# A change to a kernel

A Trainium2 kernel in raw Bass. Each change is traced through the code before it is run; then its result is given, and at the end why.

## The inputs

From the reference program:

~~~python
D_MODEL = 1024
BATCH = 1
SEQ = 128
DEPTH = 2
DEC_BATCH = 1
DEC_SEQ = 256
PAST_LEN = 128
GRID_W = 64
EPS = 1e-6
ATT_HEADS = 8
ATT_KV_HEADS = 2
HEAD_DIM = 64
ATT_GROUP = ATT_HEADS // ATT_KV_HEADS
ATT_W = ATT_HEADS * HEAD_DIM
KV_W = ATT_KV_HEADS * HEAD_DIM
ATT_COLS = ATT_W + 2 * KV_W
WINDOW = 128
BLK = 128
ROPE_BASE = 10000.0
RW_HEADS = 4
RW_HD = 64
RW_W = RW_HEADS * RW_HD
RW_W_RANK = 32
RW_A_RANK = 32
RW_G_RANK = 64
RW_COLS = 3 * RW_W + RW_W_RANK + RW_A_RANK + RW_G_RANK
RW_DECAY_SCALE = 0.606531
RW_GN_EPS = 64e-5
SSD_HEADS = 4
SSD_HD = 64
SSD_W = SSD_HEADS * SSD_HD
SSD_GROUPS = 2
SSD_STATE = 64
SSD_CONV_K = 3
SSD_CONV_DIM = SSD_W + 2 * SSD_GROUPS * SSD_STATE
SSD_CHUNK = 128
SSD_COLS = SSD_W + SSD_CONV_DIM + SSD_HEADS
IN_COLS = ATT_COLS + RW_COLS + SSD_COLS
MIX_W = ATT_W + RW_W + SSD_W
N_EXPERTS = 16
N_GROUPS = 4
EXP_PER_GROUP = N_EXPERTS // N_GROUPS
TOP_K = 2
D_FF = 256
MOE_BLK = 128
kernel_name = 'hybrid_diffusion_prefix_trunk_step'
~~~

The reference program's inputs, by name, type and shape:

~~~text
x_prompt: float32 [1, 128, 1024]
x_sample: float32 [1, 256, 1024]
cache_k: float32 [1, 2, 128, 2, 64]
cache_v: float32 [1, 2, 128, 2, 64]
state_rwkv: float32 [1, 2, 2, 4, 64, 64]
state_ssd: float32 [1, 2, 2, 4, 64, 64]
c: float32 [1, 1024]
c_ctx: float32 [1024]
w_mod: float32 [2, 1024, 6144]
b_mod: float32 [2, 6144]
norm1_w: float32 [2, 1024]
norm2_w: float32 [2, 1024]
w_in: float32 [2, 1024, 2436]
w_out: float32 [2, 1024, 1024]
q_norm_w: float32 [2, 64]
k_norm_w: float32 [2, 64]
attn_sink: float32 [2, 8]
rw_mu: float32 [2, 2, 896]
rw_w0: float32 [2, 2, 256]
rw_w_up: float32 [2, 2, 32, 256]
rw_a0: float32 [2, 2, 256]
rw_a_up: float32 [2, 2, 32, 256]
rw_g_up: float32 [2, 64, 256]
rw_k_k: float32 [2, 256]
rw_k_a: float32 [2, 256]
rw_r_k: float32 [2, 4, 64]
rw_ln_w: float32 [2, 256]
rw_ln_b: float32 [2, 256]
ssd_conv_w: float32 [2, 3, 512]
ssd_conv_b: float32 [2, 512]
ssd_dt_bias: float32 [2, 2, 4]
ssd_a_log: float32 [2, 2, 4]
ssd_d: float32 [2, 4]
ssd_norm_w: float32 [2, 256]
router_w: float32 [1024, 16]
router_bias: float32 [16]
exp_gate: float32 [2, 16, 1024, 256]
exp_up: float32 [2, 16, 1024, 256]
exp_down: float32 [2, 16, 256, 1024]
~~~

## The kernel

This version passes the check below. Parts that the changes do not touch are left out, as marked.

~~~python
import concourse.bass as bass
from concourse import mybir
from contextlib import ExitStack
DEPTH = 2
P = 128
D = 1024
KT = D // P
TILES = 3
COL = [0, P + 1, 2 * P + 1]
W = 3 * P + 1
LAT = COL[1]
TILE_COLUMNS = [(0, LAT), (LAT, COL[2]), (COL[2], W)]
SEGMENTS = [(0, 0, P), (1, LAT, W)]
# ... lines 14 to 17 left out
UQ, UK, UV, UR, URK, URV, ULORA, UZ, UX, UB, UC, UDT = 0, 4, 5, 6, 8, 10, 12, 13, 15, 17, 18, 19
# ... lines 19 to 21 left out
DT_ROWS = 64
# ... lines 23 to 40 left out
MOD_PLACES = ["start", "norm1", "sc0", "sc2", "pv1", "pv2", "rw", "rw2", "rw3", "ssd", "gate", "norm2", "rows", "held", "tail"]
MOD_AT = {(0, "start"): 1, (0, "norm1"): 3, (0, "sc0"): 1, (0, "sc2"): 1, (0, "pv1"): 1, (0, "pv2"): 1,
          (0, "rw"): 1, (0, "rw2"): 1, (0, "rw3"): 1, (0, "ssd"): 1, (0, "gate"): 1, (0, "norm2"): 1, (0, "tail"): 1,
          (1, "norm1"): 1, (1, "sc0"): 1, (1, "sc2"): 1, (1, "pv1"): 1, (1, "pv2"): 1, (1, "rw"): 1,
          (1, "rw3"): 1, (1, "ssd"): 1, (1, "gate"): 1}
# ... lines 46 to 73 left out
RW_BATCHES = [(0, 0), (0, 1), (1, 0), (2, 1), (2, 0), (1, 1)]
RW_STEPS = ["power1", "power2", "power3", "power4", "transpose", "cross0", "merge0", "cross1", "merge1"]
CHUNK = 64
CHUNKS = 2 * TILES
CONTEXT_STEPS = 2
def chunk_of(q, d):
    if q < CONTEXT_STEPS:
        return q if d == 0 else 1 - q
    return q if d == 0 else 7 - q
def batch_of(q, d):
    return RW_BATCHES.index((chunk_of(q, d) // 2, d))
def recurrence(q):
    out = [("values", q)]
    if q != 0:
        out.append(("carry", q))
    out += [("solve", q), ("state", q), ("output", q)]
    return out[:-2] + out[-1:] if q == CHUNKS - 1 else out
# ... lines 91 to 104 stand in the diff
    behind = {0: [], 2: [("factors", 0), ("factors", 1)] + recurrence(0) + recurrence(1),
              4: [("factors", 2), ("factors", 3)] + recurrence(2) + recurrence(3)}
    for first in (0, 2, 4):
        extra = behind[first]
        for n, step in enumerate(RW_STEPS):
            out += [(step, first)] + BESIDE.get((first, step), [])
# ... lines 111 to 117 stand in the diff
        if step[0] == "carry":
            out.append(("fill", "rw3"))
    return out
RW_ORDER = rw_order()
SSD_STATES = [(0, 0), (0, 1), (1, 0), (2, 1)]
# ... lines 123 to 136 left out
CONST_COLS, CONST_N = columns([
    ("ones", 128), ("ident", 128), ("bmod0", 48), ("bmod1", 48),
    ("n1_0", 8), ("n1_1", 8), ("n2_0", 8), ("n2_1", 8), ("eps", 1), ("eps_kk", 1), ("eps_gn", 1),
    ("ident64", 64), ("before", 128), ("router", 256), ("rbias", 16), ("rank16", 16), ("rank4", 4),
# ... lines 141 to 146 left out
OUT_COLUMNS = [(0, COL[2]), (COL[2], W)]
OUT_SEGMENTS = [[(0, 0, P), (1, LAT, COL[2])], [(1, COL[2], W)]]
# ... lines 149 to 159 left out
        for step in modulation_steps(l, place):
# ... lines 161 to 193 left out
        for step, t in ATT_STEPS:
# ... lines 195 to 206 left out
        for step, b in RW_ORDER:
# ... lines 208 to 321 left out
        for step, b in HELD_STEPS:
# ... lines 323 to 354 left out
def homes_of(stream, plan):
    order_of = {key: n for n, (key, _) in enumerate(plan)}
    last, number = [None] * len(HOMES), [0] * len(HOMES)
    home, before, count, early = [], [], [], set()
# ... lines 359 to 396 left out
        last[i] = n
# ... lines 398 to 401 left out
        after = []
# ... lines 403 to 413 left out
    for l in range(DEPTH):
        first = [n for n in loads if stream[n][0][:2] == ("expert", l) and
# ... lines 416 to 425 left out
def program(nc, a):
# ... lines 427 to 431 left out
    with ctx:
        def sb(name, n):
            return ctx.enter_context(nc.sbuf_tensor("sb_" + name, [P, n], fp32))
        def sem(name):
            return ctx.enter_context(nc.semaphore(name))
# ... lines 437 to 460 left out
        AREN = 14390
# ... lines 462 to 487 left out
        rw = [arena, 0, AREN]
# ... lines 489 to 493 left out
        S = [[carve(rw, 4, 64) for _ in range(2)] for _ in range(2)]
# ... lines 495 to 518 left out
        rw2 = [arena, reuse, AREN]
        tail = [u_flat, 0, 13 * (W + 2)]
        spare = [tmp, 0, 2 * W]
        g4 = [carve(rw2, 4, 4, 64) for _ in RW_BATCHES]
# ... lines 523 to 540 left out
        le = carve(ss, 8, W)
        ce = carve(ss, 8, 2 * P)
        decay_in = carve(ss, 4, 4)
        chunk_decay = carve(ss, 2, 4)
        assert ss[1] <= step_start
        ss = [arena, rw2[1], AREN]
        x_tm = carve(ss, TILES, 3 * P)
        h_mid = carve(ss, 4, 64)
        ss = [u_flat, UDT * (W + 2), U_TILES * (W + 2)]
        dtc = carve(ss, TILES, 2, DT_ROWS)
        ss = [arena, reuse, reuse + 2 * 1024]
        xdt = carve(ss, TILES, 2, 4, 64)
        ss = [arena, reuse + 2 * 1024, reuse + 6 * 1024]
        xdd = carve(ss, 4, 4, 64)
# ... lines 555 to 586 left out
        def C(name, rows=slice(0, P)):
            lo, hi = CONST_COLS[name]
            return consts[rows, lo:hi]
# ... lines 590 to 595 left out
        def bc(ap, dim, n):
            ap = ap.unsqueeze(dim)
            shape = list(ap.shape)
            shape[dim] = n
            return ap.broadcast_to(shape)
# ... lines 601 to 628 left out
        def read(*key):
            consumer = plan[index[key]][1]
            released[consumer] += 1
            assert read_no[key] == released[consumer], key
            return psum_read[consumer]
        def taken(eng, *key):
            eng.wait_ge(psum_read[plan[index[key]][1]], read_no[key])
# ... lines 636 to 642 left out
        def skip_reads(eng, consumer, l, b):
            first, end = block_groups(l, b)
            before = reads_before(consumer, first)
# ... lines 646 to 683 left out
        powers_ready = sem("powers_ready")
        matrices_ready = sem("matrices_ready")
        powers_plus_one = sem("powers_plus_one")
        cross_left_ready = sem("cross_left_ready")
# ... lines 688 to 690 left out
        silu_ready = sem("silu_ready")
        dt_parts = sem("dt_parts")
        cs_ready = sem("cs_ready")
        lat_decay_ready = sem("lat_decay_ready")
# ... lines 695 to 700 stand in the diff
        rw_mix_ready = sem("rw_mix_ready")
        zeros_set = sem("zeros_set")
        slots_cleared = sem("slots_cleared")
        assigned_ready = sem("assigned_ready")
# ... lines 705 to 721 left out
        def tokens_at(b):
            half = slice(0, SLOT) if b < EXPERTS else slice(SLOT, 2 * SLOT)
# ... lines 724 to 737 left out
        def _(sp):
# ... lines 739 to 797 left out
                        filled(sp, *stream[last][1])
                        sp.dma_start(consts[:, MIXER_CONSTS:MIXER_CONSTS + ITEM],
                                     a["consts"][:, MIXER_CONSTS:MIXER_CONSTS + ITEM]).then_inc(mixer_consts_loaded, 16)
                    load_item(stage_of(n), n, a["weights"][l * LAYER_ITEMS + where[2]])
            for t, (lo, hi) in enumerate(TILE_COLUMNS):
# ... lines 803 to 808 stand in the diff
            filled(pool, "u", 0, 3)
            pool.dma_start(x_slots.rearrange("(b p) c -> p b c", p=SLOT),
                           bc(o_flat[0:SLOT, 0:D], 1, BLOCKS)).then_inc(slots_cleared, 16)
            pool.dma_start(y_slots[STORED * SLOT:, :].rearrange("(b p) c -> p b c", p=SLOT),
                           bc(o_flat[0:SLOT, 0:D], 1, BLOCKS - STORED)).then_inc(slots_cleared, 16)
            for l in range(DEPTH):
# ... lines 815 to 824 stand in the diff
                pool.dma_start(shaped(a["new_ssd"][l], 4, 64), state_ssd[l]).then_inc(out_written, 16)
                pool.wait_ge(slots_cleared, 32)
                pool.wait_ge(rows_ready, l + 1)
                taken(pool, "hm", l, TILES - 1, 1)
                for k in range(2):
# ... lines 830 to 868 left out
                    for k, y in enumerate((y1, y2)):
                        c = k * TILES + t
                        pool.indirect_dma_start(y[:, t, :], None, y_slots,
                                                bass.IndirectOffsetOnAxis(rows[:, c:c + 1], 0))\
                            .then_inc(y_gathered[t], 16)
# ... lines 874 to 880 stand in the diff
            def next_item():
                n = items[0]
                where = stream[n][0]
                if where[0] == "expert" and where[2] >= EXPERTS:
                    ready = more_ready[where[1]][where[2] % 2 * EXPERT_ITEMS + where[3]]
# ... lines 886 to 965 left out
            def after_u(l, step):
                if step[:4] == "lora":
                    i = int(step[4])
                    parts = [("wl", (i // 2, i % 2), 0, 32), ("al", (i // 2, i % 2), 32, 64)]
# ... lines 970 to 1004 left out
                elif step == "dt_sums":
                    bank = open_bank(pe, "dts", l)
                    taken(pe, "u", l, U_PLACE[UDT])
                    mm(bank[0:DT_ROWS, 0:W], C("places"), u[:, UDT, 1:W + 1]).then_inc(psum_filled, 1)
                elif step == "rotation":
                    for i in range(5):
                        bank = open_bank(pe, "rope", l, i)
                        pe.wait_ge(qn_ready, 5 * l + i + 1)
                        mm(bank[:, 0:2 * P], C("rot"), qn[:, i, LAT:W]).then_inc(psum_filled, 1)
# ... lines 1014 to 1094 left out
            def ssd_step(l, step, k):
# ... lines 1096 to 1109 left out
                elif step == "ssd_tokens":
                    bank = open_bank(pe, "xt", l, k)
                    pe.wait_ge(silu_ready, l + 1)
# ... lines 1113 to 1115 left out
                elif step == "ssd_scores":
                    for g, p in enumerate(HALVES):
                        bank = open_bank(pe, "gt", l, k, g)
                        mm(bank[:, 0:P], u[p, UB, 1 + COL[k]:1 + COL[k] + P],
                           u[p, UC, 1 + COL[k]:1 + COL[k] + P]).then_inc(psum_filled, 1)
                elif step == "ssd_states":
                    bank = open_bank(pe, "hst", l)
                    pe.wait_ge(xdd_ready, l + 1)
# ... lines 1124 to 1129 left out
            def products(l, b):
# ... lines 1131 to 1153 left out
            def inverse_step(l, step, b):
# ... lines 1155 to 1163 left out
                elif step[:5] == "power":
                    k = int(step[-1])
                    if k == 1:
                        pe.wait_ge(powers_ready, len(RW_BATCHES) * l + b + 2)
# ... lines 1168 to 1176 left out
                    if k > 1:
                        banks_ = [open_bank(pe, "t", l, m, k) for m in pair]
                        if k == 2:
                            pe.wait_ge(matrices_ready, len(RW_BATCHES) * l + b + 2)
# ... lines 1181 to 1183 left out
                        else:
                            pe.wait_ge(powers_plus_one, len(RW_BATCHES) * l + b + k - 1)
# ... lines 1186 to 1197 left out
                elif step[:5] == "cross":
# ... lines 1199 to 1203 left out
                    else:
                        pe.wait_ge(cross_left_ready, len(RW_BATCHES) * l + b + 2)
# ... lines 1206 to 1223 left out
            def recurrence_step(l, step, q):
# ... lines 1225 to 1241 left out
                if step == "values":
                    bank = open_bank(pe, "rv", l, q)
                    for d in range(2):
                        taken(pe, "g4", l, batches[d], 1)
                    for j in range(4):
                        for d, side in enumerate(sides):
                            p = HALVES[j % 2]
                            last = mm(bank[side, 64 * j:64 * j + 64], g4[batches[d]][side, j, 0, :],
                                      rv_tm[side, j // 2, tiles[d], p])
                    last.then_inc(psum_filled, 1)
                elif step == "carry":
                    banks_ = [open_bank(pe, "rS", l, q, half) for half in range(2)]
                    if q == CONTEXT_STEPS:
# ... lines 1255 to 1257 left out
                    for i in range(2):
                        for d, side in enumerate(sides):
                            for half, p in enumerate(HALVES):
# ... lines 1261 to 1276 left out
                elif step == "state":
                    banks_ = [open_bank(pe, "st", l, q, d) for d in range(2)]
                    taken(pe, "kbt", l, batches[1])
                    for j in range(4):
                        for d, side in enumerate(sides):
                            i, p = j // 2, HALVES[j % 2]
# ... lines 1283 to 1285 left out
                    for j in range(4):
                        for d, side in enumerate(sides):
                            i, p = j // 2, HALVES[j % 2]
# ... lines 1289 to 1292 left out
                elif step == "output":
                    banks_ = [open_bank(pe, "y", l, q, d) for d in range(2)]
                    taken(pe, "x", l, q)
                    for k, left in ((1, None), (3, x_sol)):
                        for j in range(4):
                            for d, side in enumerate(sides):
                                i, p = j // 2, HALVES[j % 2]
                                lhsT = rv_tm[side, i, tiles[d], p] if left is None else left[side, j, :]
                                last = mm(banks_[d][p, i * 64:i * 64 + 64], lhsT, g4[batches[d]][side, j, k, :],
# ... lines 1302 to 1304 left out
                    if q:
                        bank = open_bank(pe, "yS", l, q)
                        for i in range(2):
                            for d in range(2):
                                for p in HALVES:
# ... lines 1310 to 1313 left out
            def mixer_ends(l):
# ... lines 1315 to 1323 left out
                    mm(bank[:, 0:W], C("head"), sq[:, i, :]).then_inc(psum_filled, 1)
                fill(l, "ssd")
                ssd_output(l, 2)
                fill(l, "gate")
            def ssd_output(l, t):
# ... lines 1329 to 1334 stand in the diff
                    for g in range(2):
                        for hh, p in enumerate(HALVES):
                            last = mm(banks_[g][p, 0:P], xdt[:, t, d, 2 * g + hh, :], le[:, 4 * d + 2 * g + hh, c0:c1],
                                      d == 0, d == 1 and t == 0)
                        if d == 1 and t == 0:
# ... lines 1340 to 1342 left out
                for d in range(2):
                    src = shaped(Lp("sssd"), 4, 64) if t == 1 + d else h_mid
                    for g, hh in ((0, 0), (1, 1), (0, 1), (1, 0)):
                        q = HALVES[g]
                        last = mm(banks_[g][HALVES[hh], 0:P], src[q, 2 * d + hh, :],
                                  ce[q, 4 * d + 2 * g + hh, (t - 1) * P:t * P], False, d == 1)
# ... lines 1349 to 1391 left out
            def moe(l):
                rw_ = shaped(C("router"), KT, 32)
                for half, tiles in enumerate(((0, 1), (2,))):
                    bank = open_bank(pe, "lg", l, half)
                    for k in range(KT):
                        pe.wait_ge(h_ready, KT * (3 * l + 1 + half) + k + 1)
                        for t in tiles:
                            last = mm(bank[32 * t:32 * t + 32, 0:P], rw_[:, k, :], hT[:, k, COL[t]:COL[t] + P],
# ... lines 1400 to 1404 left out
                for t in range(TILES):
                    for k in range(2):
                        bank = open_bank(pe, "hm", l, t, k)
                        for i in range(4):
                            last = tr(bank[:, i * P:(i + 1) * P], hT[:, 4 * k + i, COL[t]:COL[t] + P])
# ... lines 1410 to 1513 left out
                def more(b):
# ... lines 1515 to 1523 left out
                    with pe.Else():
                        first, end = block_groups(l, b)
                        pe.wait_ge(psum_filled, first)
                        for consumer in "av":
                            pe.wait_ge(psum_read[consumer], reads_before(consumer, first))
                        pe.nop().then_inc(psum_filled, end - first)
# ... lines 1530 to 1560 left out
        def _(act):
            chain = [0]
            def link(ins):
                chain[0] += 1
                ins.then_inc(chain_a, 1)
                act.wait_ge(chain_a, chain[0])
            def f(out, in_, func, **kw):
                return nc.scalar.activation(out, in_, func, **kw)
            def roots_next():
                nc.scalar.preload_act_table_set("natural_log_exp_and_others")
            def inverse_root(out, n, eps, *key, cols=(0, W)):
                bank = filled(act, *key)
                link(f(out, bank[:, cols[0]:cols[1]], ACT.Ln, bias=C(eps), scale=1.0 / n))
                f(out, out, ACT.Exp, scale=-0.5).then_inc(read(*key), 1)
# ... lines 1575 to 1580 left out
            def fill(l, place):
                for kind, ml, c in modulation_steps(l, place):
# ... lines 1583 to 1585 left out
                    f(mod_rows[c % 2][:, 0:P], bank[:, 0:P], ACT.Copy).then_inc(read("mod", ml, c), 1)
# ... lines 1587 to 1613 left out
            def shifts(before, first, segments):
                for k in range(KT):
                    act.wait_ge(h_scaled, before + k + 1)
                    for g, lo, hi in segments:
                        last = f(hT[:, k, lo:hi], hT[:, k, lo:hi], ACT.Identity,
                                 bias=mod[:, first + k, g:g + 1])
                    last.then_inc(h_ready, 1)
            def in_projection(l):
                for c in range(U_TILES):
# ... lines 1623 to 1626 left out
                    if c % 2:
                        bank = filled(act, "u", l, c)
                        tile = U_ORDER[c]
                        f(u[:, tile, 1:W + 1], bank[:, 0:W], ACT.Copy).then_inc(read("u", l, c), 1)
# ... lines 1631 to 1642 left out
            def after_u(l, step):
                if step[:4] == "lora":
# ... lines 1645 to 1649 left out
                    if i < 2:
                        bank = filled(act, "gg", l, i)
                        f(gate_rw[:, i, :], bank[:, 0:W], ACT.Copy).then_inc(read("gg", l, i), 1)
                    if i == 3:
                        roots_next()
                elif step == "key_squares":
                    both = shaped(tmp[:, :], 2, W)
                    logarithms(both, 1, "eps_kk", [("kkn", l, i) for i in range(2)])
                    f(both, both, ACT.Exp, scale=-0.5).then_inc(kk_root_ready, 1)
                elif step == "rw_values":
                    for i in range(2):
                        bank = filled(act, "rvt", l, i)
                        f(rv_tm[:, i, :, :], shaped(bank[:, 0:3 * P], 3, P), ACT.Copy).then_inc(read("rvt", l, i), 1)
                elif step == "qk_squares":
                    logarithms(qn, 64, "eps", [("qkms", l, i) for i in range(5)])
                    for i in range(5):
                        f(qn[:, i, :], qn[:, i, :], ACT.Exp, scale=-0.5).then_inc(qk_root_ready, 1)
                    act.wait_ge(decay_arg_ready, l + 1)
                    for d in range(2):
                        incl, s = (csum, DECAY) if d == 0 else (sgw, -DECAY)
                        last = f(kb[:, 0, d, :, :], incl[:, 2 * d:2 * d + 2, :], ACT.Exp, scale=s)
                    last.then_inc(kb_exp_ready, 1)
                elif step == "v_columns":
                    bank = filled(act, "vt", l)
                    f(v_tm, shaped(bank[:, 0:3 * P], 3, P), ACT.Copy).then_inc(read("vt", l), 1)
                elif step == "dt_sums":
                    bank = filled(act, "dts", l)
                    f(u[0:DT_ROWS, UDT, 1:W + 1], bank[0:DT_ROWS, 0:W], ACT.Copy).then_inc(read("dts", l), 1)
            def attention(l):
                def exps(t):
# ... lines 1680 to 1682 left out
                    for i in range(8):
                        g, m = heads_of(t, i)
                        h = 4 * g + m
                        if i % 4 == 0:
                            act.wait_ge(shifted_ready, 2 * (TILES * l + t) + i // 4 + 1)
                            f(att_cols[:, c + 32 + i:c + 36 + i], att_cols[:, c + 24 + i:c + 28 + i], ACT.Exp)
                        if t:
                            part = filled(act, "sc", l, t, i)[:, 0:n]
                        else:
                            part = filled(act, "sc", l, 0, g)[:, m * P:(m + 1) * P]
                        last = f(probs[t % 2][:, h, 0:n], part, ACT.Exp, bias=att_cols[:, c + 8 + i:c + 9 + i],
                                 scale=64 ** -0.5, accum_out=att_cols[:, c + 16 + i:c + 17 + i])
# ... lines 1695 to 1698 left out
                def copies(t):
                    for g in range(2):
                        for b in range(key_tiles(t)):
                            if plan[index["pT", l, t, g, b]][1] == "a":
                                bank = filled(act, "pT", l, t, g, b)
                                filled(act, "pv", l, t - 1)
                                f(probsT[:, b, 4 * g:4 * g + 4, :], shaped(bank[:, :], 4, P), ACT.Copy)\
                                    .then_inc(read("pT", l, t, g, b), 1)
                    bank = filled(act, "pv", l, t)
                    f(o[:, 0:4, COL[t]:COL[t] + P], shaped(bank[:, :], 4, P), ACT.Copy)\
                        .then_inc(read("pv", l, t), 1)
                def factors(d):
                    Dd, Fd = csum[:, 2 * d:2 * d + 2, :], sgw[:, 2 * d:2 * d + 2, :]
                    incl, excl, s = (Dd, Fd, -DECAY) if d == 0 else (Fd, Dd, DECAY)
                    f(ar[:, d, :, 0, :], excl, ACT.Exp, scale=s)
                    last = f(ar[:, d, :, 1, :], incl, ACT.Exp, scale=s)
                    if d:
                        last = f(decay_half, half_total, ACT.Exp, scale=DECAY)
                    last.then_inc(ar_exp_ready, 1)
                for step, t in ATT_STEPS:
                    if step == "scores":
                        exps(t)
                        if t == 1:
                            factors(0)
                        if t != 1:
                            fill(l, f"sc{t}")
                        if t == 2:
                            ssd_steps(l)
                            act.wait_ge(conv_ready, l + 1)
                            f(u[:, UX:UDT, 1:W + 1], conv, ACT.Silu).then_inc(silu_ready, 1)
                            f(u[:, UZ:UZ + 2, 1:W + 1], u[:, UZ:UZ + 2, 1:W + 1], ACT.Silu).then_inc(z_ready, 1)
                            roots_next()
                    else:
                        copies(t)
                        if t == 0:
                            factors(1)
                        if t:
                            fill(l, f"pv{t}")
            def ssd_steps(l):
                z = dt_t[0:DT_ROWS, :]
                raw = u[0:DT_ROWS, UDT, 1:W + 1]
                b1 = Lc("dtb", 0, slice(0, DT_ROWS))
                link(f(dta[0:DT_ROWS, :], raw, ACT.Abs, bias=b1))
                f(z, raw, ACT.Relu, bias=b1)
                f(neg_a[0:DT_ROWS, 0:1], Lc("alog", 0, slice(0, DT_ROWS)), ACT.Exp)
                link(f(dta[0:DT_ROWS, :], dta[0:DT_ROWS, :], ACT.Exp, scale=-1.0))
                f(dta[0:DT_ROWS, :], dta[0:DT_ROWS, :], ACT.Ln, bias=1.0).then_inc(dt_parts, 1)
            def rwkv_step(l, step, b):
# ... lines 1747 to 1749 left out
                s = b % 2
                def copy(out, *key):
                    bank = filled(act, *key)
                    n = out.shape[1] * out.shape[2]
# ... lines 1754 to 1761 stand in the diff
                        f(le[:, k, :], bank[:, 0:W], ACT.Copy).then_inc(read("cs", l, k), 1)
                elif step == "ssd_carry":
                    taken(act, "cs", l, 7)
                    f(ce, le[:, :, LAT:W], ACT.Exp).then_inc(lat_decay_ready, 1)
                elif step == "ssd_tokens":
# ... lines 1767 to 1775 stand in the diff
                        filled(act, "t", l, b, 3)
                        bank = filled(act, "p", l, b, 3)
                        f(power[0][:, 1, :, :], shaped(bank[:, 256:512], 4, 64), ACT.Copy)\
                            .then_inc(read("p", l, b, 3), 1)
                    elif k < 3:
                        if k == 1:
                            act.wait_ge(matrices_ready, len(RW_BATCHES) * l + b + 2)
                        for m in (1, 0):
                            if k == 2 and m == 0:
                                filled(act, "t", l, b, 2)
                            elif k == 2:
                                act.wait_ge(powers_plus_one, len(RW_BATCHES) * l + b + 1)
# ... lines 1788 to 1793 left out
                elif step == "merge0":
                    copy(inv[1], "t", l, b + 1, 5)
                    copy(invT[b + 1], "tt", l, b + 1, 0)
                elif step == "merge1":
                    copy(invT[b + 1], "tt", l, b + 1, 1)
                elif step == "factors":
# ... lines 1800 to 1806 left out
            def moe(l):
                for half, rows in enumerate((slice(0, 64), slice(64, 96))):
                    bank = filled(act, "lg", l, half)
                    f(logits[rows, :], bank[rows, 0:P], ACT.Copy).then_inc(read("lg", l, half), 1)
# ... lines 1811 to 1813 left out
                for t in range(TILES):
                    for k in range(2):
                        bank = filled(act, "hm", l, t, k)
                        f(h_tm[:, t, 512 * k:512 * k + 512], bank[:, :], ACT.Copy).then_inc(read("hm", l, t, k), 1)
# ... lines 1818 to 1824 left out
                def copy_tokens(b):
                    bank = filled(act, "xb", l, b)
                    f(turned_at(b), shaped(bank[:, :], KT, SLOT), ACT.Copy).then_inc(read("xb", l, b), 1)
                def gathered(pair):
                    for k in range(2):
                        bank = filled(act, "xp", l, pair, k)
                        f(xbT[:, 2 * pair:2 * pair + 2, 4 * k:4 * k + 4, :].rearrange("p b c s -> p c b s"),
                          shaped(bank[:, :], 4, 2, SLOT), ACT.Copy).then_inc(read("xp", l, pair, k), 1)
# ... lines 1833 to 1840 left out
                for b in range(STORED):
# ... lines 1842 to 1851 left out
                    if b == 5:
                        for t in range(TILES):
                            bank = filled(act, "oh", l, t)
                            f(share[:, t, :, :], shaped(bank[:, :], HELD, P), ACT.Copy).then_inc(read("oh", l, t), 1)
# ... lines 1856 to 1869 left out
                for step, b in HELD_STEPS:
# ... lines 1871 to 1876 left out
                    elif step == "hT" and b in TURNED_BY_ACT:
                        bank = filled(act, "hT", l, b)
                        f(hidT[b % 2], bank[:, 0:P], ACT.Copy).then_inc(read("hT", l, b), 1)
# ... lines 1880 to 1883 left out
            for l in range(DEPTH):
# ... lines 1885 to 1895 left out
                f(both, both, ACT.Exp, scale=-0.5).then_inc(gn_root_ready, 1)
# ... lines 1897 to 1902 left out
        def _(dve):
            v = nc.vector
            chain = [0]
            def link(ins):
                chain[0] += 1
                ins.then_inc(chain_v, 1)
                dve.wait_ge(chain_v, chain[0])
            def tt(out, x, y, op):
                return v.tensor_tensor(out, x, y, op)
            def stt(out, x, s, y, op0, op1):
                return v.scalar_tensor_tensor(out, x, s, y, op0, op1)
# ... lines 1914 to 1951 left out
            def rotation(l):
                for i in range(5):
                    bank = filled(dve, "rope", l, i)
                    link(tt(tmp[:, 0:2 * P], bank[:, 0:2 * P], C("sin"), ALU.mult))
                    tt(qn[:, i, LAT:W], qn[:, i, LAT:W], C("cos"), ALU.mult).then_inc(read("rope", l, i), 1)
# ... lines 1957 to 2027 left out
            def token_shift(l, *tiles):
# ... lines 2029 to 2033 left out
                for j in tiles:
                    last = stt(mixed_tiles[j], u[:, UR + j, 0:W], Lc("mu0", j), mixed_tiles[j], ALU.mult, ALU.add)
                link(last)
                for j in tiles:
                    last = stt(mixed_tiles[j], u[:, UR + j, 2:W + 2], Lc("mu1", j), mixed_tiles[j], ALU.mult, ALU.add)
# ... lines 2039 to 2045 left out
            def decay_sums(l):
# ... lines 2047 to 2050 left out
                for t in range(TILES):
                    ends = csum[:, :, COL[t]:COL[t] + P].rearrange("p k (c n) -> p k c n", n=CHUNK)[:, :, :, CHUNK - 1]
                    last = ts(half_total[:, :, 2 * t:2 * t + 2], ends, -0.5, None, ALU.mult)
                link(last)
                for t in range(TILES):
                    part = csum[:, :, COL[t]:COL[t] + P].rearrange("p k (c n) -> p k c n", n=CHUNK)
                    last = tt(part, part, bc(half_total[:, :, 2 * t:2 * t + 2], 3, CHUNK), ALU.add)
                link(last)
                tt(sgw, csum, sgw, ALU.subtract).then_inc(decay_arg_ready, 1)
            def bonus_inputs(l):
                link(token_shift(l, 0, 1))
                for i in range(2):
                    last = stt(sq[:, 2 + i, :], mixed_r[:, i, :], Lc("rk", i), mixed_k[:, i, :], ALU.mult, ALU.mult)
# ... lines 2064 to 2068 left out
            def key_factors(l):
                taken(dve, "al", l, 1, 1)
                for d in range(2):
                    last = stt(kb[:, 1, d, :, :], kdir, -1.0, asig[:, 2 * d:2 * d + 2, :], ALU.mult, ALU.mult)
# ... lines 2073 to 2092 left out
            def first_states(l):
                latent = shaped(Lp("srw"), 4, 64)
                for d in range(2):
                    k = slice(2 * d, 2 * d + 2)
                    c = chunk_of(CONTEXT_STEPS, d)
                    last = tt(S[1][0][:, k, :], latent[:, k, :], bc(decay_half[:, k, c], 2, 64), ALU.mult)
# ... lines 2099 to 2104 left out
            def rwkv_step(l, step, b):
                if step == "fill":
                    fill(l, b)
                elif step in RW_STEPS or step in ("products", "bases"):
                    inverse_step(l, step, b)
                elif step[:4] == "ssd_":
                    ssd_step(l, step, b)
# ... lines 2112 to 2142 stand in the diff
                            e = COL[t] + (P - 1 if d == 0 else 0)
                            last = v.tensor_copy(decay_in[:, i, :], le[:, 4 * d:4 * d + 4, e])
                        link(last)
                    for g in range(2):
                        bank = filled(dve, "gt", l, k, g)
                        for r in (2 * g, 4 + 2 * g):
# ... lines 2149 to 2162 stand in the diff
                            v.tensor_copy(state_ssd[l][:, 2 * d:2 * d + 2, :], src)
                        else:
                            for g, q in enumerate(HALVES):
                                for hh in range(2):
                                    last = stt(h_mid[q, 2 * d + hh, :], init[q, 2 * d + hh, :],
                                               chunk_decay[q, i - 2, 2 * g + hh:2 * g + hh + 1], src[q, hh, :],
                                               ALU.mult, ALU.add)
                    last.then_inc(read("hst", l), 1)
            def inverse_step(l, step, b):
                pair = (b, b + 1)
                one = bc(C("ident64"), 1, 4)
                def four(bank, at=0):
                    return shaped(bank[:, at:at + 256], 4, 64)
                if step == "products":
                    mask = bc(bc(C(f"rw{RW_BATCHES[b][1]}"), 1, 2), 1, 2)
                    for half in range(2):
                        bank = filled(dve, "g4", l, b, half)
                        tt(g4[b].rearrange("p j (a k) n -> p j a (k n)", k=2)[:, half::2, :, :],
                           shaped(bank[:, :], 2, 2, P), mask, ALU.mult)\
                            .then_inc(read("g4", l, b, half), 1)
                elif step == "bases":
# ... lines 2184 to 2186 left out
                    for s, m in enumerate(pair):
                        for half in range(2):
                            bank = filled(dve, "nd", l, m, half)
                            tt(power[s][:, 0, half::2, :], shaped(bank[:, 0:P], 2, 64),
                               bc(C(f"nd{RW_BATCHES[m][1]}"), 1, 2), ALU.mult).then_inc(read("nd", l, m, half), 1)
                    taken(dve, "g4", l, b + 1, 1)
                    for s, m in enumerate(pair):
                        tt(power[s][:, 1, :, :], g4[m][:, :, 2, :], bc(C("inv")[:, 0:64], 1, 4), ALU.mult)\
                            .then_inc(powers_ready, 1)
# ... lines 2196 to 2199 left out
                    for i, q in enumerate(HALVES):
                        last = tt(inv[1][HALVES[1 - i]], power[1][q, 0, :, :], bc(C("ident64", q), 1, 4), ALU.add)
                    last.then_inc(matrices_ready, 1)
                elif step[:5] == "power" and step != "power1":
# ... lines 2204 to 2209 left out
                    if k == 3:
                        bank = filled(dve, "p", l, b + 1, 3)
                        dve.wait_ge(powers_plus_one, len(RW_BATCHES) * l + b + 2)
                        tt(power[1][:, 1, :, :], four(bank, 256), one, ALU.add).then_inc(read("p", l, b + 1, 3), 1)
                    bank = filled(dve, "t", l, b, k)
                    if k == 2:
                        dve.wait_ge(matrices_ready, len(RW_BATCHES) * l + b + 1)
# ... lines 2217 to 2219 left out
                elif step[:5] == "cross":
                    k = int(step[-1])
                    mask = C("inv")[:, 64 * (1 + k):64 * (2 + k)]
                    for m in range(2):
                        bank = filled(dve, "cross", l, b + m, k)
                        tt(cross[m], four(bank), bc(mask, 1, 4), ALU.mult).then_inc(read("cross", l, b + m, k), 1)
                elif step == "merge0":
# ... lines 2227 to 2229 left out
                    v.tensor_copy(invT[b], four(bank)).then_inc(read("tt", l, b, 0), 1)
                elif step == "merge1":
                    bank = filled(dve, "tt", l, b, 1)
                    v.tensor_copy(invT[b], four(bank)).then_inc(read("tt", l, b, 1), 1)
            def recurrence_step(l, step, q):
                chain, final = int(q >= CONTEXT_STEPS), q == CONTEXT_STEPS - 1
# ... lines 2236 to 2242 left out
                elif step == "state":
                    if q:
                        if q > CONTEXT_STEPS or q == 1:
# ... lines 2246 to 2252 left out
                    for d in range(2):
                        bank = filled(dve, "st", l, q, d)
                        c = chunk_of(q, d)
                        for i in range(2):
# ... lines 2257 to 2259 left out
                            part = bank[:, i * 64:i * 64 + 64]
# ... lines 2261 to 2286 left out
            def rwkv_norm(l):
# ... lines 2288 to 2291 left out
                for i in range(2):
                    bank = filled(dve, "gnm", l, i)
                    stt(y_rw[:, i, :], bank[:, 0:W], -1.0 / 64, y_rw[:, i, :], ALU.mult, ALU.add).then_inc(read("gnm", l, i), 1)
# ... lines 2295 to 2360 left out
            def routing(l):
# ... lines 2362 to 2366 left out
                first, more = rt[:, 17, 16:32], rt[:, 17, 32:48]
# ... lines 2368 to 2407 left out
                tt(g3(19), shaped(bank[:, 0:48], TILES, 16), bc(first, 1, TILES), ALU.add).then_inc(read("pos", l), 1)
# ... lines 2409 to 2447 left out
            def moe(l):
# ... lines 2449 to 2461 left out
                def shares(t):
                    slots = bc(shaped(C("slot"), HELD, SLOT), 2, 2)
                    row, w = rt[:, 22, 6:12], w12
# ... lines 2465 to 2610 left out
def constants():
    import numpy as np
    i = np.arange(P)
    row, col = i[:, None], i[None, :]
# ... lines 2615 to 2661 left out
def kernel(**inputs):
# ... lines 2663 to 2753 left out
    rw = r["new_rw"].reshape(DEPTH, 2, 64, 2, 2, 64).transpose(0, 3, 4, 1, 5, 2).reshape(1, DEPTH, 2, 4, 64, 64)
# ... lines 2755 to 2757 left out
~~~

## The check

Each version is built for the chip and then run in the instruction-level simulator with its race detector on. The run must end, and the outputs must be finite and agree with the reference within bounds. A version can fail by a data race, a semaphore race, a deadlock, NaN or inf, wrong values, a read of memory that it has not written, or a refusal by the build. The simulator fills memory that was never written with NaN and refuses most reads of bytes that still belong to an earlier tile.

## Change 1, to the kernel above

~~~diff
--- before.py
+++ after.py
@@ -91,14 +91,14 @@
 BESIDE = {
     (0, "power1"): [("ssd_rows", 3), ("ssd_carry", 0)], (0, "power2"): [("products", 2)],
     (0, "power3"): [("products", 3)], (0, "power4"): [("ssd_tokens", 0)], (0, "transpose"): [("ssd_tokens", 1)],
-    (0, "cross0"): [("fill", "rw"), ("ssd_tokens", 2)], (0, "merge0"): [("ssd_args", 0)],
-    (0, "cross1"): [("bases", 2), ("ssd_args", 1)], (0, "merge1"): [("ssd_args", 2)],
-    (2, "power1"): [("products", 4), ("ssd_args", 3)], (2, "power2"): [("products", 5), ("ssd_decays", 0)],
-    (2, "power3"): [("ssd_args", 4)], (2, "power4"): [("ssd_args", 5)], (2, "transpose"): [("ssd_args", 6)],
-    (2, "cross0"): [("ssd_args", 7)], (2, "merge0"): [("ssd_decays", 1), ("ssd_queries", 0)],
-    (2, "cross1"): [("bases", 4), ("ssd_queries", 1)], (2, "merge1"): [("ssd_queries", 2)],
-    (4, "power1"): [("fill", "rw2"), ("ssd_queries", 3)], (4, "power2"): [("ssd_values", 0)],
-    (4, "power3"): [("ssd_values", 1)], (4, "power4"): [("ssd_values", 2)], (4, "transpose"): [("ssd_scores", 0)],
+    (0, "cross0"): [("fill", "rw"), ("ssd_tokens", 2)], (0, "merge0"): [],
+    (0, "cross1"): [("bases", 2), ], (0, "merge1"): [],
+    (2, "power1"): [("products", 4), ], (2, "power2"): [("products", 5), ("ssd_decays", 0)],
+    (2, "power3"): [], (2, "power4"): [], (2, "transpose"): [],
+    (2, "cross0"): [], (2, "merge0"): [("ssd_decays", 1), ],
+    (2, "cross1"): [("bases", 4), ], (2, "merge1"): [],
+    (4, "power1"): [("fill", "rw2"), ], (4, "power2"): [],
+    (4, "power3"): [], (4, "power4"): [], (4, "transpose"): [("ssd_scores", 0)],
     (4, "cross0"): [("ssd_scores", 1)], (4, "merge0"): [("ssd_scores", 2)]}
 def rw_order():
     out = [("products", 0), ("products", 1), ("bases", 0), ("ssd_columns", 0)] + [("ssd_rows", k) for k in range(3)]
@@ -111,7 +111,7 @@
             k = -(-len(extra) // (len(RW_STEPS) - n))
             out += extra[:k]
             extra = extra[k:]
-    out += [("ssd_ends", 0), ("factors", 4), ("factors", 5)] + recurrence(4)
+    out += [("factors", 4), ("factors", 5)] + recurrence(4)
     out += [("ssd_states", 0)]
     for step in recurrence(5):
         out.append(step)
@@ -695,6 +695,9 @@
         le_arg_ready = sem("le_arg_ready")
         le_ready = sem("le_ready")
         xdd_ready = sem("xdd_ready")
+        ends_kept = sem("chunk_decays_kept")
+        queries_ready = sem("queries_ready")
+        values_ready = sem("values_ready")
         gated_sq_ready = sem("gated_sq_ready")
         z_ready = sem("z_ready")
         mix_ready = sem("mix_ready")
@@ -803,6 +806,7 @@
                 taken(sp, "yt", DEPTH - 1, t, 1)
                 sp.dma_start(shaped(a["y"][:, :], KT, W)[:, :, lo:hi], xT[:, :, lo:hi]).then_inc(y_out_written, 16)
             sp.wait_ge(y_out_written, 16 * TILES)
+        HALVES = (slice(0, 64), slice(64, P))
         @block.gpsimd
         def _(pool):
             pool.wait_ge(zeros_set, 1)
@@ -815,10 +819,50 @@
                 pool.wait_ge(kv_copied, 2 * (l + 1))
                 pool.dma_start(a["new_k"][l], new_k[l][:, :]).then_inc(out_written, 16)
                 pool.dma_start(a["new_v"][l], new_v[l][:, :]).then_inc(out_written, 16)
-                for b in range(len(RW_BATCHES)):
-                    pool.wait_ge(powers_ready, len(RW_BATCHES) * l + b - b % 2 + 2)
-                    left = g4[b][:, :, 2, :]
-                    pool.tensor_tensor(left, left, bc(C("ident64"), 1, 4), ALU.add).then_inc(cross_left_ready, 1)
+                def cross_parts(first):
+                    for b in (first, first + 1):
+                        pool.wait_ge(powers_ready, len(RW_BATCHES) * l + b - b % 2 + 2)
+                        left = g4[b][:, :, 2, :]
+                        pool.tensor_tensor(left, left, bc(C("ident64"), 1, 4), ALU.add).then_inc(cross_left_ready, 1)
+                def decay_masks(d):
+                    for t in range(TILES):
+                        part = le[:, 4 * d:4 * d + 4, COL[t]:COL[t] + P]
+                        last = pool.tensor_tensor(part, part, bc(C(f"ssd{d}"), 1, 4), ALU.add)
+                    last.then_inc(le_arg_ready, 1)
+                def queries():
+                    for i, (t, d) in enumerate(SSD_STATES[2:]):
+                        e = (t - 1) * P + (P - 1 if d == 0 else 0)
+                        last = pool.tensor_copy(chunk_decay[:, i, :], ce[:, 4 * d:4 * d + 4, e])
+                    last.then_inc(ends_kept, 1)
+                    pool.wait_ge(ends_kept, l + 1)
+                    for g, q in enumerate(HALVES):
+                        for d in range(2):
+                            r = 4 * d + 2 * g
+                            pool.tensor_tensor(ce[q, r:r + 2, :], ce[q, r:r + 2, :], bc(u[q, UC, 1 + LAT:1 + W], 1, 2),
+                                               ALU.mult).then_inc(queries_ready, 1)
+                def weighted_values():
+                    pool.wait_ge(queries_ready, 4 * (l + 1))
+                    for t in range(TILES):
+                        taken(pool, "xt", l, t)
+                        xv = x_tm[:, t, 0:2 * P].rearrange("p (h c) -> p h c", h=4)
+                        for d in range(2):
+                            last = pool.tensor_tensor(xdt[:, t, d, :, :], xv, bc(dtc[:, t, 0, 32 * d:32 * d + 4], 2, 64),
+                                                      ALU.mult)
+                        last.then_inc(values_ready, 1)
+                cross_parts(0)
+                pool.wait_ge(lat_decay_ready, l + 1)
+                decay_masks(0)
+                cross_parts(2)
+                decay_masks(1)
+                pool.wait_ge(silu_ready, l + 1)
+                queries()
+                weighted_values()
+                cross_parts(4)
+                taken(pool, "gt", l, 0, 0)
+                pool.wait_ge(values_ready, TILES * (l + 1))
+                for i, (t, d) in enumerate(SSD_STATES):
+                    last = pool.tensor_tensor(xdd[:, i, :, :], xdt[:, t, d, :, :], bc(decay_in[:, i, :], 2, 64), ALU.mult)
+                last.then_inc(xdd_ready, 1)
                 taken(pool, "st", l, CONTEXT_STEPS - 1, 1)
                 pool.dma_start(shaped(a["new_rw"][l], 4, 64), state_rw[l]).then_inc(out_written, 16)
                 taken(pool, "hst", l)
@@ -874,7 +918,6 @@
                 for b in (EXPERTS + 2, EXPERTS + 3):
                     pool.wait_ge(more_xb_loaded[l][b - EXPERTS], 16)
             pool.wait_ge(out_written, 16 * 4 * DEPTH)
-        HALVES = (slice(0, 64), slice(64, P))
         @block.tensor
         def _(pe):
             items = [0]
@@ -1329,6 +1372,7 @@
                 c0, c1 = COL[t], COL[t] + P
                 banks_ = [open_bank(pe, "ys", l, t, g) for g in range(2)]
                 taken(pe, "gt", l, t, 1)
+                pe.wait_ge(values_ready, TILES * l + t + 1)
                 if t:
                     taken(pe, "hst", l)
                 for d in range(2):
@@ -1754,8 +1798,9 @@
                     f(out, shaped(bank[:, 0:n], out.shape[1], out.shape[2]), ACT.Copy).then_inc(read(*key), 1)
                 if step == "ssd_columns":
                     bank = filled(act, "dtt", l)
-                    f(dtc, bank[:, 0:6 * DT_ROWS].rearrange("p (t k r) -> p t k r", t=TILES, k=2), ACT.Copy)\
-                        .then_inc(read("dtt", l), 1)
+                    parts = bank[:, 0:6 * DT_ROWS].rearrange("p (t k r) -> p t k r", t=TILES, k=2)
+                    f(dtc[:, :, 0, :], parts[:, :, 0, :], ACT.Copy)
+                    f(dtc[:, :, 1, :], parts[:, :, 1, :], ACT.Copy, scale=-1.0).then_inc(read("dtt", l), 1)
                 elif step == "ssd_rows":
                     for k in (b, 4 + b):
                         bank = filled(act, "cs", l, k)
@@ -1767,9 +1812,13 @@
                     bank = filled(act, "xt", l, b)
                     f(x_tm[:, b, :], bank[:, 0:3 * P], ACT.Copy).then_inc(read("xt", l, b), 1)
                 elif step == "ssd_decays":
-                    act.wait_ge(le_arg_ready, 8 * l + 4 * (b + 1))
-                    part = le[:, 4 * b:4 * b + 4, :]
-                    f(part, part, ACT.Exp).then_inc(le_ready, 1)
+                    act.wait_ge(le_arg_ready, 2 * l + b + 1)
+                    taken(act, "dtt", l)
+                    for k in range(4):
+                        for t in range(TILES):
+                            part, row = le[:, 4 * b + k, COL[t]:COL[t] + P], 32 * b + k
+                            last = f(part, part, ACT.Exp, bias=dtc[:, t, 1, row:row + 1])
+                    last.then_inc(le_ready, 1)
                 elif step[:5] == "power":
                     k = int(step[-1])
                     if k == 3:
@@ -2112,31 +2161,7 @@
                 else:
                     recurrence_step(l, step, b)
             def ssd_step(l, step, k):
-                if step == "ssd_args":
-                    d, row = k // 4, 32 * (k // 4) + k % 4
-                    dve.wait_ge(lat_decay_ready, l + 1)
-                    taken(dve, "dtt", l)
-                    for t in range(TILES):
-                        part = le[:, k, COL[t]:COL[t] + P]
-                        last = stt(part, part, dtc[:, t, 1, row:row + 1], C(f"ssd{d}"), ALU.subtract, ALU.add)
-                    last.then_inc(le_arg_ready, 1)
-                elif step == "ssd_queries":
-                    if k == 0:
-                        dve.wait_ge(lat_decay_ready, l + 1)
-                        dve.wait_ge(silu_ready, l + 1)
-                        for i, (t, d) in enumerate(SSD_STATES[2:]):
-                            e = (t - 1) * P + (P - 1 if d == 0 else 0)
-                            last = v.tensor_copy(chunk_decay[:, i, :], ce[:, 4 * d:4 * d + 4, e])
-                        link(last)
-                    g, d = divmod(k, 2)
-                    q, r = HALVES[g], 4 * d + 2 * g
-                    tt(ce[q, r:r + 2, :], ce[q, r:r + 2, :], bc(u[q, UC, 1 + LAT:1 + W], 1, 2), ALU.mult)
-                elif step == "ssd_values":
-                    taken(dve, "xt", l, k)
-                    xv = x_tm[:, k, 0:2 * P].rearrange("p (h c) -> p h c", h=4)
-                    for d in range(2):
-                        tt(xdt[:, k, d, :, :], xv, bc(dtc[:, k, 0, 32 * d:32 * d + 4], 2, 64), ALU.mult)
-                elif step == "ssd_scores":
+                if step == "ssd_scores":
                     if k == 0:
                         dve.wait_ge(le_ready, 2 * (l + 1))
                         for i, (t, d) in enumerate(SSD_STATES):
@@ -2149,14 +2174,10 @@
                             x = le[:, r:r + 2, COL[k]:COL[k] + P]
                             last = tt(x, x, bc(bank[:, 0:P], 1, 2), ALU.mult)
                         last.then_inc(read("gt", l, k, g), 1)
-                elif step == "ssd_ends":
-                    taken(dve, "gt", l, TILES - 1, 1)
-                    for i, (t, d) in enumerate(SSD_STATES):
-                        last = tt(xdd[:, i, :, :], xdt[:, t, d, :, :], bc(decay_in[:, i, :], 2, 64), ALU.mult)
-                    last.then_inc(xdd_ready, 1)
                 elif step == "ssd_states":
                     init = shaped(Lp("sssd"), 4, 64)
                     bank = filled(dve, "hst", l)
+                    dve.wait_ge(queries_ready, 4 * (l + 1))
                     for i, (t, d) in enumerate(SSD_STATES):
                         src = shaped(bank[:, i * P:(i + 1) * P], 2, 64)
                         if t == 0:
~~~

### Trace

1. The diff, in order.
- `BESIDE` and `rw_order`: every `ssd_args`, `ssd_queries`, `ssd_values` and `ssd_ends` entry leaves the ordered streams.
- Semaphores: `chunk_decays_kept`, `queries_ready` and `values_ready` are added. `HALVES` moves above the Pool block.
- Pool: it gains `cross_parts`, `decay_masks`, `queries`, `weighted_values` and the `xdd` loop. These touch `g4`, `le`, `ce`, `chunk_decay`, `xdt` and `xdd`.
- PE `ssd_output`: gains a wait on `values_ready`.
- ACT `ssd_columns`: negates the second half of `dtc`. ACT `ssd_decays`: takes that half as a bias in twelve activations.
- DVE: loses four branches with their waits. `ssd_states` gains a wait on `queries_ready`.

2. Removed waits. Gone from DVE are `lat_decay_ready`, `taken(dve, "dtt", l)`, `silu_ready`, the `link(last)` behind the `chunk_decay` copies, `taken(dve, "xt", l, k)` and `taken(dve, "gt", l, TILES - 1, 1)`. Also gone is something unwritten: the place of these operations in the DVE stream, between the recurrence steps. Pool has no recurrence steps, so any buffer whose reuse was guarded by that place needs a new wait, unless Pool's other waits already cover it.

3. Decay masks. Old: le − dtc + mask, then exp. New: Pool adds the mask, and ACT computes exp(le + bias) with bias = −dtc, from `scale=-1.0`. The values agree. `row = 32 * b + k` matches `32 * (k // 4) + k % 4`. Counts: `decay_masks` adds 1 per direction, so layer 0 reaches 1 then 2 and layer 1 reaches 3 then 4. ACT waits for `2 * l + b + 1`, which is 1, 2, 3, 4. The `ce` exponential reads `le` before the masks write it, ordered by `pool.wait_ge(lat_decay_ready, l + 1)`. ACT's bias reads `dtc` behind `taken(act, "dtt", l)`, whose increment sits on the second copy.

4. Operands on Pool. `le`, `ce`, `xdt`, `xdd`, `u` and constants are SBUF, and no Pool operand is a PSUM bank, which the Trainium skill forbids to GPSIMD. `xdt` uses [128, 4, 64] with a broadcast of `dtc[:, t, 0, 32d:32d+4]`; the shapes match. That half of `dtc` comes from the first ACT copy. The `xt` wait follows a later ACT instruction than `ssd_columns`, and ACT is strict FIFO. This closes on the count of "a" reads, if `xt` and `dtt` are consumed by ACT, as the code shows.

5. Queries. `chunk_decay` is copied from `ce` before `ce` is multiplied, with `ends_kept` at l + 1 between: 1, then 2. Four products raise `queries_ready` to 4(l + 1). DVE `ssd_states` and Pool `weighted_values` wait for exactly that. PE's read of `ce` follows `taken(pe, "hst", l)`, and `hst` is released only after DVE has seen `queries_ready`. Closed.

6. Values counts. Each tile adds 1: layer 0 gives 1, 2, 3. PE waits for `TILES * l + t + 1`, and the `xdd` loop for 3(l + 1). The RAW on `xdt` closes. The remaining question is whose bytes `xdt` takes.

7. Bytes of `xdt`. `rw2 = [arena, reuse, AREN]` starts at `reuse`, and `g4 = [carve(rw2, 4, 4, 64) for _ in RW_BATCHES]` is the first carve printed from it. Each takes 1024 columns. `ss = [arena, rw2[1], AREN]` shows that a carve advances the second element, so carving runs upward.
- `g4[0]`: reuse to reuse + 1024. `g4[1]`: to reuse + 2048. `g4[2]`: to reuse + 3072.
- `xdt`, 3·2·4·64 = 1536 columns from `reuse`: covers `g4[0]` and half of `g4[1]`.
- `xdd`, 1024 columns from reuse + 2048: exactly `g4[2]`.

So Pool must not write `xdt` until PE has finished reading `g4[0]` and `g4[1]`.

8. Who reads `g4[0]` and `g4[1]`, and when. `batch_of(0, 0)`: chunk 0, tile 0, pair (0, 0), index 0. `batch_of(0, 1)`: chunk 1, tile 0, index 1. For q = 1 the indices are again 0 and 1. PE "values" reads `g4[batches[d]][side, j, 0, :]` and "output" reads `g4[batches[d]][side, j, k, :]` with k = 1 and 3. These come from `behind[2]`: 2 factors, 4 steps of recurrence(0), 5 of recurrence(1), 11 in all over nine places. By the ceiling rule the takes are 2, 2, 1, 1, 1, 1, 1, 1, 1. So values(0) follows (2, power2), output(0) follows (2, power4), values(1) follows (2, transpose), and output(1) follows (2, merge1).

9. Old place of the write: `ssd_values 0` beside (4, power2), after all of that in the DVE stream, behind DVE's `state` work for q = 1.

10. New place. Pool's waits before the first `xdt` write are:
- `powers_ready` ≥ 4 in layer 0, from `bases 2` at (0, cross1);
- `lat_decay_ready` ≥ 1, from `ssd_carry` at (0, power1);
- `silu_ready` ≥ 1, raised in ACT's attention steps;
- `queries_ready` ≥ 4, Pool's own;
- `taken(pool, "xt", l, 0)`, from (0, cross0).

Could one imply output(1)? The latest in the stream is `bases 2` at (0, cross1), which stands before (0, merge1) and the whole `first = 2` round. None of them follows values(0). `cross_parts(4)`, whose `powers_ready` ≥ 6 comes from (2, cross1), is called after `weighted_values()`; even that lies before output(1) at (2, merge1). So the write of `xdt[:, 0]` on Pool and the PE reads of `g4[0]` in values(0), output(0), values(1) and output(1) have no ordering.

11. Correcting any idea that PE orders it from its side: the PE wait in "values" is `taken(pe, "g4", l, batches[d], 1)`, which tracks DVE's evacuation of the products, not Pool's overwrite. PE's only printed waits on `values_ready` are in `ssd_output`. The conflict is real on the same 128 partitions.

12. `xdd` over `g4[2]`. Pool waits for `taken(pool, "gt", l, 0, 0)`, raised in `ssd_scores 0` at (4, transpose). `behind[4]` has 12 entries; takes 2, 2, 2, 1, 1 place seven of them (factors and recurrence(2)) through transpose, so values(3) follows at (4, cross0). q = 3 uses chunk 3, tile 1, index 2, so it reads `g4[2]`. Pool may write `xdd` there before or during that read: a second conflict of the same kind.

13. Weighing. The semaphore arithmetic, the sign of the bias and Pool legality hold. The aliasing does not: two Pool writes lost the stream order that held them behind PE's reads, and no remaining printed wait restores it. Wrong numbers may follow, but the race detector would meet the unordered write of `xdt` against PE's reads of `g4[0]` first. The expected failure is a data race in layer 0.

Verdict before the run: it fails with a data race (chance of passing: 5 in 100).

### Result

The version failed with a data race.

~~~text
RaceCondition: Single-core race (core 0)
WRITE(sb_arena) without proper synchronization with prior op READ(sb_arena) which is PE instruction #1113, but this WRITE is only synchronized with PE instructions through #976.
Prior Instruction I-3173 :  PE Matmult wait:S[psum_read_by_vector]>=40 out=[dt.float32@bank5_set:[[512, 64], [1, 64]]] in=[dt.float32@sb_arena_set+3080:[[14390, 64], [1, 64]], dt.float32@sb_arena_set+5200:[[14390, 64], [1, 64]]] start_tensor_calc=True stop_tensor_calc=True tile_size=(64, 64) tile_position=(0, 0) 
Current Instruction I-1314 :  PL TensorTensor wait:S[psum_read_by_scalar]>=81 out=[dt.float32@sb_arena_set+5200:[[14390, 128], [1, 256]]] in=[dt.float32@sb_arena_set+12368:[[14390, 128], [1, 256]], dt.float32@sb_u_set+7353:[[7740, 128], [1, 4], [0, 64]]] op=AluOpType.mult 
~~~

## Trying a fix

Step 10 found this: the write at `sb_arena_set+5200` is Pool's first `xdt` product, PE #1113 reads `g4[0]` there, and Pool is synchronized only through #976. Pool must wait for `y` of step 1. Step 12's `xdd` over `g4[2]` needs `y` of step 3.

~~~diff
--- before.py
+++ after.py
@@ -843,4 +843,5 @@
                 def weighted_values():
                     pool.wait_ge(queries_ready, 4 * (l + 1))
+                    taken(pool, "y", l, CONTEXT_STEPS - 1, 1)
                     for t in range(TILES):
                         taken(pool, "xt", l, t)
@@ -860,4 +861,5 @@
                 cross_parts(4)
                 taken(pool, "gt", l, 0, 0)
+                taken(pool, "y", l, CONTEXT_STEPS + 1, 1)
                 pool.wait_ge(values_ready, TILES * (l + 1))
                 for i, (t, d) in enumerate(SSD_STATES):
~~~

A released `y` bank of step 1 follows the last PE reads of `g4[0]` and `g4[1]`; that of step 3 follows those of `g4[2]`. Both outputs precede the PE work that needs the Pool results, and step 1's precedes the cross steps needing `cross_parts(4)`, so no deadlock is expected. The left-out evacuation of `y`, and another lost order hidden behind this race, remain the risks. Chance of passing: 80 in 100.

The patched version passed the check.

The run confirms that both waits together remove the reported race and hide no further fault that the check finds; it was not run on a chip. The `xdd` wait was not tested alone. That a released `y` bank covers the last `g4` reads rests on left-out output lines. The patch cures the fault and keeps all work on Pool. The `xdt` products can now start only after output(1) and the `xdd` products only after output(3), so they can still overlap the later recurrence steps. `cross_parts(4)` now also stands behind the wait for output(1).

## Why change 1 failed

A WRITE by one engine must be synchronized with another engine's prior READ of the same bytes; the race message reports that this is missing here between Pool and PE. Before the change, `ssd_values` stood beside (4, power2) on DVE, behind `filled(dve, "t", l, b, k)`. That fill comes from PE work after output(1), and matmuls complete in program order. A chip is exposed too: the Trainium skill's architecture overview calls unsynced concurrent access to the same memory a real hazard (not run).

The trace in hindsight. Steps 7, 8 and 10 decided it: the overlap from `reuse`, the late readers, and Pool's waits that all precede values(0). Step 10's list of Pool's waits leaves out earlier ones such as `kv_copied` and Pool's own `ends_kept`; the message shows that none of Pool's waits reaches PE #1113. Step 10 also misplaces one wait: it puts the `xt` read of tile 0 at (0, cross0), but `ssd_tokens 0` stands beside (0, power4) and (0, cross0) holds `ssd_tokens 2`. Both come before values(0), so the finding stands.

Step 12 is false where it says the takes "place seven of them" and "values(3) follows at (4, cross0)". The takes 2, 2, 2, 1, 1 add to eight, so values(3) follows (4, transpose), after `ssd_scores 0`. The conflict on `g4[2]` stands, since output(3) follows (4, merge1). No message names it; the patched version waits for it with `taken(pool, "y", l, CONTEXT_STEPS + 1, 1)`.

Step 4 rested on which engine consumes `xt` and `dtt`, and step 7 partly on left-out lines around `reuse`; the message's offset 5200 bears the latter out.

To carry over. When operations move from an ordered stream to another engine, check each written buffer for aliases whose bytes overlap it anywhere, and find an ordering, direct or through other waits, that puts the write after the last use of the old contents.
